# A change to a kernel

A Trainium2 kernel in Tile. Each change is traced through the code before it is run; then its result is given, and at the end why.

## The inputs

From the reference program:

~~~python
D_MODEL = 1024
BATCH = 1
SEQ = 1024
DEPTH = 1
D_MIX = D_MODEL
M_HEADS = 4
M_DH = 96
M_W = M_HEADS * M_DH
M_CHUNK = 64
M_CONV = 4
A_HEADS = 6
A_KV = 2
A_DH = 64
A_W = A_HEADS * A_DH
A_KVW = A_KV * A_DH
WINDOW = 128
S_HEADS = 4
S_DH = 64
S_W = S_HEADS * S_DH
S_BLOCK = 128
EPS = 1e-6
SPLITS = (M_W, M_W, M_HEADS, M_HEADS, M_W,
          A_W, A_KVW, A_KVW, A_W,
          S_W, S_W, S_W, S_W)
N_IN = int(sum(SPLITS))
OFFSETS = tuple(int(o) for o in np.cumsum(SPLITS)[:-1])
N_META = 16
D_CONV = D_MODEL
CONV_WIDTH = 31
N_HEADS = 8
HEAD_DIM = 128
N_KV_HEADS = 2
N_IDX_HEADS = 8
IDX_DIM = 64
TOPK_MAX = 256
D_FF = 2816
FFN_CONV_WIDTH = 3
ROPE_THETA = 10000.0
Q_BLOCK = 128
META_BONUS = 1e30
COLS = (
    2 * D_CONV,
    N_HEADS * HEAD_DIM,
    N_KV_HEADS * HEAD_DIM,
    N_KV_HEADS * HEAD_DIM,
    N_IDX_HEADS * IDX_DIM,
    IDX_DIM,
    N_IDX_HEADS,
    2 * D_MODEL,
)
D_IN_PROJ = sum(COLS)
_drawn_inputs = setup_inputs
def setup_inputs(seed=0):
    out = dict(first_inputs(seed))
    for name, value in second_inputs(seed + 1).items():
        if name != "x":
            out[name + "_2"] = value
    return out
def setup_inputs(seed=0):
    import zlib
    import numpy as np
    out = dict(_drawn_inputs(seed))
    spreads = {}
    factors = {'g_post': 2.927,
     'm_conv_b': 6.033,
     'm_b_i': 64.0,
     'm_norm_g': 4.487,
     'm_skip': 6.975,
     'a_sinks': 41.068,
     'conv_ln_g_2': 2.883,
     'conv_ln_b_2': 23.974,
     'conv_dw_b_2': 8.0,
     'ffn_dw_b_2': 8.0}
    for name, (base, spread) in spreads.items():
        noise = np.random.default_rng([zlib.crc32(name.encode()), seed]).standard_normal(out[name].shape)
        drawn = base * np.exp(spread * noise) if base else spread * noise
        out[name] = __import__('jax').numpy.asarray(drawn.astype(out[name].dtype))
    for name, factor in factors.items():
        out[name] = (out[name] * factor).astype(out[name].dtype)
    return out
~~~

## The kernel

This version passes the check below. Parts that the changes do not touch are left out, as marked.

~~~python
from contextlib import ExitStack
import numpy as np
import concourse.bacc as _bacc
import concourse.bass as bass
import concourse.tile as tile
from concourse import mybir
from concourse._compat import with_exitstack
from concourse.bass_utils import run_bass_kernel_spmd
F32 = mybir.dt.float32
F32R = mybir.dt.float32r
BF16 = mybir.dt.bfloat16
U16 = mybir.dt.uint16
I32 = mybir.dt.int32
AF = mybir.ActivationFunctionType
OP = mybir.AluOpType
AX = mybir.AxisListType
PSUM = bass.MemoryType.PSUM
DRAM = bass.MemoryType.DRAM
P = 128
D = 1024
T = 1024
NM = 16
L = T + NM
EPS = 1e-6
BIG = 1e30
DFF = 2816
HT = 512
NU = 45
NT2 = 7
NHF = 6
NLT = 3
NSB = 11
NCV = 4
NDQ = 4
UW = 544
HW = (528, 512)
CH = ((0, 0, 264), (0, 264, 528), (1, 0, 256), (1, 256, 512))
WCOLS = 1056
A_PERM = [0, 3, 1, 4, 2, 5]
VEC = (
    ("c", 8), ("b_mod", 24), ("g_pre", 8), ("g_post", 8), ("m_conv_w", 12), ("m_conv_b", 3),
    ("m_norm_g", 3), ("m_skip", 3), ("m_b_i", 1), ("m_b_f", 1), ("a_sinks", 6),
    ("mix_norm_g", 8), ("conv_ln_g", 8), ("conv_ln_b", 8), ("conv_dw_w", 248), ("conv_dw_b", 8),
    ("ffn_norm_g", 8), ("ffn_dw_w", 132), ("ffn_dw_b", 44), ("final_norm_g", 8),
)
VOFF = {}
_o = 0
for _n, _w in VEC:
    VOFF[_n] = (_o, _w)
    _o += _w
NVEC = _o
def lay_features(v):
    return np.ascontiguousarray(v.reshape(-1, P).T)
def lay_taps(w):
    t, c = w.shape
    return np.ascontiguousarray(w.reshape(t, c // P, P).transpose(2, 1, 0).reshape(P, -1))
def lay_weight(w):
    k, n = w.shape
    return np.ascontiguousarray(w.reshape(k // P, P, n // P, P).transpose(2, 1, 0, 3))
def lay_moving(w, per):
    k, n = w.shape
    return np.ascontiguousarray(w.reshape(k // (P * per), per, P, n).transpose(0, 2, 1, 3))
def shape_constants():
    i = np.arange(P)
    r = i[:, None]
    c = i[None, :]
    ident = (r == c).astype(np.float32)
    ones = np.ones((P, P), np.float32)
    strict = np.where(c < r, 0.0, -BIG).astype(np.float32)
    tri_t = np.where(r <= c, 0.0, BIG).astype(np.float32)
    causal = np.where(c <= r, 0.0, -BIG).astype(np.float32)
    cap = np.where(c <= r, 3.4e38, -3.0e38).astype(np.float32)
    s = np.arange(2 * P)[None, :]
    rel = P + r - s
    band = (rel >= 0) & (rel < P)
    slopes = 2.0 ** (-8.0 * np.arange(1, 7) / 6)
    swa = [np.where(band, -(np.float32(slopes[h]) * rel.astype(np.float32)), -BIG) for h in range(6)]
    first = np.zeros((P, P), np.float32)
    first[:, 0:NM] = np.where(i[None, 0:NM] <= i[:, None] % NM, 0.0, -BIG)
    return np.ascontiguousarray(np.concatenate([ident, ones, strict, tri_t, causal, cap, first], 1)), \
        np.ascontiguousarray(np.stack(swa, 1).astype(np.float32))
def rope_tables():
    pos = np.arange(L, dtype=np.float32)
    out = []
    for half in (64, 32):
        inv = (10000.0 ** (-np.arange(half) / half)).astype(np.float32)
        ang = (pos[:, None] * inv[None, :]).astype(np.float32)
        cos, sin = np.cos(ang).T, np.sin(ang).T
        reps = P // (2 * half)
        out.append(np.concatenate([cos, cos] * reps, 0))
        out.append(np.concatenate([-sin, sin] * reps, 0))
    return np.ascontiguousarray(np.stack(out, 1).astype(np.float32))
class Kernel:
    def __init__(self, ctx, tc, io, out, dbg=None):
        self.ctx, self.tc, self.nc, self.io, self.out, self.dbg = ctx, tc, tc.nc, io, out, dbg
    def pool(self, name, bufs, space=None):
        kw = {} if space is None else {"space": space}
        return self.ctx.enter_context(self.tc.tile_pool(name=name, bufs=bufs, **kw))
    def setup(self):
        nc = self.nc
        self.cp = self.pool("cp", 1)
        self.wp = self.pool("wp", 1)
        self.up = self.pool("up", NU)
        self.pp = self.pool("pp", 1, PSUM)
        self.t2, self.stat = self.t2_main, self.tp
        self.dp = self.pool("dp", 1, DRAM)
        self.vec = self.cp.tile([P, NVEC], F32, name="vec")
        nc.sync.dma_start(self.vec, self.io["vec"])
        d = lambda n, shape: self.dp.tile(shape, F32, name=n)
        self.sgd, self.yd = d("sgd", [2, 8, P, HT]), d("yd", [2, 8, P, HT])
        self.sd = [d(f"sd{f}", [8, P, HW[f]]) for f in range(2)]
        self.qid, self.kd, self.qd = d("qid", [4, P, L]), d("kd", [2, P, L]), d("qd", [8, P, L])
        self.mkd = self.dp.tile([8, P, L], BF16, name="mkd")
        self.ud, self.mbd = (d(n, [8, P, L]) for n in ("ud", "mbd"))
        self.gd, self.cvd, self.od = d("gd", [16, P, L]), d("cvd", [8, P, L]), d("od", [8, P, L])
        self.h2, self.s2, self.h3 = {}, {}, {}
        self.bits = self.cp.tile([P, 33], I32, name="bits")
        nc.sync.dma_start(self.bits, self.io["bits"])
        self.cst = self.cp.tile([P, 7, P], F32, name="cst")
        nc.sync.dma_start(self.cst, self.io["cst"].rearrange("p (a b) -> p a b", b=P))
        self.ident, self.ones, self.strict, self.tri_t, self.causal, self.cap = (self.cst[:, i] for i in range(6))
    def v(self, name, j=0, n=1):
        o, w = VOFF[name]
        return self.vec[:, o + j:o + j + n]
    def unit(self, shape, dt=F32, name="u"):
        return self.up.tile(list(shape), dt, name=name, tag="unit", bufs=NU)
    def cv(self, n, name, dt=F32):
        return self.up.tile([P, UW], dt, name=name, tag="cv", bufs=NCV)[:, :n]
    def dq(self, n, name, dt=F32):
        w = UW if dt not in (BF16, U16) else 2 * UW
        return self.up.tile([P, w], dt, name=name, tag="dq", bufs=NDQ)[:, :n]
    def hf(self, n, name, dt=F32):
        return self.up.tile([P, 264], dt, name=name, tag="hf", bufs=NHF)[:, :n]
    def sb(self, n, name, dt=F32):
        return self.up.tile([P, UW], dt, name=name, tag="sb", bufs=NSB)[:, :n]
    def mm(self, n):
        t = self.pp.tile([P, 512], F32, name="mm", tag="mm", bufs=2)
        return t[:, :n]
    def sc(self, n=512):
        t = self.pp.tile([P, 512], F32, name="sc", tag="sc", bufs=2)
        return t[:, :n]
    def tp(self, n=512):
        t = self.pp.tile([P, 512], F32, name="tp", tag="tp", bufs=2)
        return t[:, :n]
    def ot(self, n=512):
        t = self.pp.tile([P, 512], F32, name="ot", tag="ot", bufs=2)
        return t[:, :n]
    def split(self, hi, lo, x, eng=None):
        self.nc.scalar.activation(hi, x, AF.Copy)
        (eng or self.nc.vector).tensor_sub(lo, x, hi.bitcast(F32))
    def load_w(self, dram, a, b, eng=None):
        raw, hi, lo = (
            self.wp.tile([P, WCOLS], dt, name=n, tag=n, bufs=bufs)[:, :a * b].rearrange("p (a b) -> p a b", b=b)
            for n, dt, bufs in (("wraw", F32, 2), ("whi", F32R, 3), ("wlo", F32R, 3)))
        self.nc.sync.dma_start(raw, dram)
        self.split(hi, lo, raw, eng or self.nc.gpsimd)
        return hi, lo
    def gemm(self, ps, w, xs, lo, hi):
        wh, wl = w
        n, last = 0, 3 * len(xs) - 1
        for k, (xh, xl) in enumerate(xs):
            for a, b in ((wh, xh), (wh, xl), (wl, xh)):
                self.nc.tensor.matmul(ps, a[:, k], b[:, lo:hi], start=n == 0, stop=n == last)
                n += 1
    def rsqrt(self, y, ms, t):
        nc = self.nc
        nc.scalar.activation(y, ms, AF.Ln)
        nc.scalar.activation(y, y, AF.Exp, scale=-0.5)
        nc.vector.tensor_tensor(t, y, y, op=OP.mult)
        nc.vector.scalar_tensor_tensor(t, t, -0.5, ms, op0=OP.mult, op1=OP.mult)
        nc.vector.scalar_tensor_tensor(y, t, 1.5, y, op0=OP.add, op1=OP.mult)
    def sigmoid(self, out, x):
        nc = self.nc
        nc.scalar.activation(out, x, AF.Exp, scale=-1.0)
        nc.scalar.activation(out, out, AF.Ln, bias=1.0)
        nc.scalar.activation(out, out, AF.Exp, scale=-1.0)
    def lt(self, n=512, name="lt", p=P):
        return self.up.tile([P, UW], F32, name=name, tag="lt", bufs=NLT)[:p, :n]
    def t2_main(self, n=512, name="t2", p=P):
        return self.up.tile([P, UW], F32, name=name, tag="t2", bufs=NT2)[:p, :n]
    def rstd(self, acc, count):
        nc = self.nc
        n = acc.shape[-1]
        y, t, ms = self.t2(n, "rs_y"), self.t2(n, "rs_t"), self.t2(n, "rs_ms")
        for o in range(0, n, 512):
            e = min(n, o + 512)
            ps = self.stat(e - o)
            nc.tensor.matmul(ps, self.ones, acc[:, o:e], start=True, stop=True)
            nc.vector.tensor_scalar(ms[:, o:e], ps, 1.0 / count, EPS, op0=OP.mult, op1=OP.add)
        self.rsqrt(y, ms, t)
        return y
    def sumsq(self, tiles):
        nc = self.nc
        acc = None
        for t in tiles:
            n = t.shape[-1]
            if acc is None:
                acc = self.t2(n, "ss_acc")
                nc.scalar.activation(acc, t, AF.Square)
            else:
                sq = self.t2(n, "ss_sq")
                nc.scalar.activation(sq, t, AF.Square)
                nc.vector.tensor_tensor(acc, acc, sq, op=OP.add)
        return acc
    def stream(self, src, n, name):
        for k in range(8):
            t = self.t2(n, name)
            self.nc.sync.dma_start(t, src(k))
            yield t
    def mod_part(self, g):
        nc = self.nc
        ps = self.tp(8)
        for j in range(8):
            for i in range(2):
                w = self.unit([P, 4, P], name="wmod")
                nc.sync.dma_start(w, self.io["w_mod"][8 * g + j][:, 4 * i:4 * i + 4])
                for k in range(4):
                    nc.tensor.matmul(ps[:, j:j + 1], w[:, k], self.ca[:, 4 * i + k:4 * i + k + 1],
                                     start=i + k == 0, stop=i + k == 4)
        nc.vector.tensor_tensor(self.mod[:, 8 * g:8 * g + 8], ps, self.v("b_mod", 8 * g, 8), op=OP.add)
    def x_in(self, f):
        return lambda k: self.io["xT"][k][:, HT * f:HT * f + HT]
    def norm_in(self, f):
        nc = self.nc
        if f == 0:
# ... lines 226 to 233 left out
            self.ga = self.cp.tile([P, 8], F32, name="ga")
# ... lines 235 to 251 left out
    def start(self):
        nc = self.nc
        nc.scalar.preload_act_table_set("natural_log_exp_and_others")
        self.ca = self.cp.tile([P, 8], F32, name="ca")
        self.sigmoid(self.ca, self.v("c", 0, 8))
        nc.vector.tensor_tensor(self.ca, self.ca, self.v("c", 0, 8), op=OP.mult)
        self.mod = self.cp.tile([P, 24], F32, name="mod")
        self.h = {}
        self.norm_in(0)
    def proj(self, f, j):
        w = self.load_w(self.io["w_in1"][j], 8, P)
        ps = self.mm(HT)
        self.gemm(ps, w, self.h[f], 0, HT)
        return ps
    def v_group(self, f, g, n, evac):
        nc = self.nc
        w = [self.load_w(self.io[f"w_v{g}"][i], 4, n) for i in range(2)]
        for b in range(4):
            ps = self.mm(n)
            m = 0
            s = slice(P * b, P * b + P)
# ... lines 273 to 278 left out
    def mlstm_in(self, f):
# ... lines 280 to 319 left out
        g["ift"] = self.mp.tile([P, 2, 4, 4], F32, name="ift", bufs=2)
# ... lines 321 to 325 left out
        def evac1(b, ps):
            nc.scalar.activation(g["v1"][b][:, 0:2, 0:96], ps[:, 0:192].rearrange("p (h e) -> p h e", h=2), AF.Copy)
            nc.vector.tensor_copy(flat[b][:, 194:258], ps[:, 192:256])
            nc.vector.tensor_copy(g["ift"][:, :, b], ps[:, 256:264].rearrange("p (g h) -> p g h", g=2))
        def evac2(b, ps):
            nc.vector.tensor_copy(flat[b][:, 258:290], ps[:, 0:32])
            nc.vector.tensor_copy(flat[b][:, 291:387], ps[:, 32:128])
            nc.scalar.activation(self.av[f][:, b], ps[:, 128:256], AF.Copy)
        self.v_group(f, 1, 264, evac1)
        self.v_group(f, 2, 256, evac2)
    def mlstm(self, f):
# ... lines 337 to 341 left out
        li, lf, b, a, cm, mt, wi, em, ws, tmp = (t[0:16, P * i:P * i + P] for t in pairs for i in range(2))
        ps = self.tp(256)
        nc.tensor.transpose(ps[0:16, 0:P], g["ift"][:, 0].rearrange("p c h -> p (c h)"), ident)
        nc.tensor.transpose(ps[0:16, P:2 * P], g["ift"][:, 1].rearrange("p c h -> p (c h)"), ident)
# ... lines 346 to 353 left out
        nc.vector.tensor_tensor_scan(cm, a, a, -3.0e38, op0=OP.max, op1=OP.bypass)
        pr = self.tp(64)
        nc.tensor.matmul(pr[0:1, 0:16], b[:, 127:128], ident[0:16, 0:16], start=True, stop=True)
        nc.tensor.matmul(pr[0:1, 16:32], cm[:, 127:128], ident[0:16, 0:16], start=True, stop=True)
        row = mp.tile([1, 6, 16], F32, name="g_row")
        nc.vector.tensor_copy(row[:, 0:2].rearrange("p a b -> p (a b)"), pr[0:1, 0:32])
        grow, arow, mnext, mprev, mlast, carry = (row[:, i] for i in range(6))
        mfin = mp.tile([1, 4], F32, name="g_mfin", bufs=2)
        for h in range(4):
            nc.vector.tensor_tensor_scan(mnext[:, h:16:4], arow[:, h:16:4], grow[:, h:16:4],
                                         self.mfin[:, h:h + 1] if f else 0.0, op0=OP.max, op1=OP.add)
        if f:
            nc.vector.tensor_copy(mprev[:, 0:4], self.mfin)
        else:
            nc.vector.memset(mprev[:, 0:4], 0.0)
        nc.vector.tensor_copy(mprev[:, 4:16], mnext[:, 0:12])
        nc.vector.tensor_copy(mfin, mnext[:, 12:16])
        self.mfin = mfin
        nc.vector.tensor_tensor(mlast, mprev, arow, op=OP.max)
        nc.vector.tensor_sub(carry, mprev, mlast)
        nc.scalar.activation(carry, carry, AF.Exp)
        pc = self.tp(64)
        nc.tensor.matmul(pc[0:16, 0:1], mprev, ones[0:1, 0:1], start=True, stop=True)
        nc.tensor.matmul(pc[0:16, 1:2], mlast, ones[0:1, 0:1], start=True, stop=True)
        nc.tensor.matmul(pc[0:96, 32:48], ones[0:1, 0:96], carry, start=True, stop=True)
        col = mp.tile([16, 2], F32, name="g_col")
        nc.vector.tensor_copy(col[:, 0:1], pc[0:16, 0:1])
        nc.vector.tensor_scalar(col[:, 1:2], pc[0:16, 1:2], -1.0, None, op0=OP.mult)
        carb = mp.tile([96, 16], F32, name="carb")
        nc.vector.tensor_copy(carb, pc[0:96, 32:48])
        nc.vector.tensor_scalar(mt, cm, col[:, 0:1], None, op0=OP.max)
        nc.scalar.activation(wi, mt, AF.Exp, scale=-1.0, bias=col[:, 0:1])
        nc.vector.tensor_tensor(tmp, b, mt, op=OP.add)
        nc.scalar.activation(em, tmp, AF.Exp, scale=-1.0)
        nc.scalar.activation(ws, a, AF.Exp, bias=col[:, 1:2])
        pt = self.tp(64)
        for i, t in enumerate((a, wi, em, ws)):
            nc.tensor.transpose(pt[:, 16 * i:16 * i + 16], t, ident[0:16, 0:16])
        tk = mp.tile([P, 4, 16], F32, name="g_tk")
        nc.vector.tensor_copy(tk.rearrange("p a b -> p (a b)"), pt)
        a_t, wi_t, em_t, ws_t = (tk[:, i] for i in range(4))
        num = []
        for c in range(4):
            ci = 4 * f + c
            r = slice(4 * c, 4 * c + 4)
            s = slice(P * c, P * c + P)
            qp, kp = self.sc(), self.sc()
            q3, k3 = (t[0:96].rearrange("p (h t) -> p h t", h=4) for t in (qp, kp))
            tok = self.tp(384).rearrange("p (h e) -> p h e", h=4)
            for h in range(4):
                nc.tensor.matmul(q3[:, h], wqk[0][:, h], cuh[h][:, s], start=True, stop=True)
            for h in range(4):
                nc.tensor.matmul(k3[:, h], wqk[1][:, h], cuh[h][:, s], start=True, stop=True)
            for h in range(4):
                nc.tensor.matmul(tok[:, h], cuh[h][:, s], wqk[1][:, h], start=True, stop=True)
            q = self.t2(512, "m_q", 96).rearrange("p (h t) -> p h t", h=4)
            k = self.t2(512, "m_k", 96).rearrange("p (h t) -> p h t", h=4)
            kt = self.t2(384, "m_kt").rearrange("p (h t) -> p h t", h=4)
            nc.scalar.activation(q, q3, AF.Copy, scale=96 ** -0.5)
            nc.vector.tensor_copy(k, k3)
            nc.scalar.activation(kt, tok, AF.Copy)
            mb = self.sc().rearrange("p (h t) -> p h t", h=4)
            for h in range(4):
                nc.tensor.matmul(mb[:, h], ident[0:16, 4 * c + h:4 * c + h + 1].to_broadcast([16, P]), mt,
                                 start=True, stop=True)
            w = self.t2(512, "m_w").rearrange("p (h t) -> p h t", h=4)
            for h in range(4):
                nc.vector.scalar_tensor_tensor(w[:, h], mb[:, h], a_t[:, 4 * c + h:4 * c + h + 1], self.tri_t,
                                               op0=OP.subtract, op1=OP.max)
            nc.scalar.activation(w, w, AF.Exp, scale=-1.0)
            st = self.sc().rearrange("p (h t) -> p h t", h=4)
            for h in range(4):
                nc.tensor.matmul(st[:, h], k[:, h], q[:, h], start=True, stop=True)
            nc.vector.tensor_tensor(w, st, w, op=OP.mult)
            v1 = g["v1"][c]
            nm = self.unit([P, 4, 97], name="num")
            num.append(nm)
            p2 = self.ot(388).rearrange("p (h e) -> p h e", h=4)
            for h in range(4):
                nc.tensor.matmul(p2[:, h], w[:, h], v1[:, h], start=True, stop=True)
            if ci:
                p1 = self.ot(388).rearrange("p (h e) -> p h e", h=4)
                for h in range(4):
                    nc.tensor.matmul(p1[:, h], q[:, h], self.ct[:, h], start=True, stop=True)
                nc.vector.tensor_tensor(nm, p1, wi_t[:, r].unsqueeze(2).to_broadcast([P, 4, 97]), op=OP.mult)
                nc.vector.tensor_tensor(nm, nm, p2, op=OP.add)
            else:
                nc.vector.tensor_copy(nm, p2)
            if ci < 7:
                vw = self.t2(388, "m_vw").rearrange("p (h t) -> p h t", h=4)
                nc.gpsimd.tensor_tensor(vw, v1, ws_t[:, r].unsqueeze(2).to_broadcast([P, 4, 97]), op=OP.mult)
                pc2 = self.ot(388)[0:96].rearrange("p (h e) -> p h e", h=4)
                for h in range(4):
                    nc.tensor.matmul(pc2[:, h], kt[:, h], vw[:, h], start=True, stop=True)
                nct = mp.tile([96, 4, 97], F32, name="m_ct", bufs=2)
                if ci:
                    nc.vector.tensor_tensor(nct, self.ct, carb[:, r].unsqueeze(2).to_broadcast([96, 4, 97]), op=OP.mult)
                    nc.vector.tensor_tensor(nct, nct, pc2, op=OP.add)
                else:
                    nc.vector.tensor_copy(nct, pc2)
                self.ct = nct
        d, t, ss, y = (mp.tile([P, 16], F32, name=n) for n in ("mo_d", "mo_t", "mo_s", "mo_y"))
        for i, nm in enumerate(num):
            den = nm[:, :, 96]
            nc.vector.scalar_tensor_tensor(d[:, 4 * i:4 * i + 4], den, -1.0, den, op0=OP.mult, op1=OP.max)
            sq = self.t2(384, "mo_sq").rearrange("p (h e) -> p h e", h=4)
            nc.vector.tensor_tensor(sq, nm[:, :, 0:96], nm[:, :, 0:96], op=OP.mult)
            nc.vector.tensor_reduce(ss[:, 4 * i:4 * i + 4], sq, axis=AX.X, op=OP.add)
        nc.vector.tensor_tensor(d, d, em_t, op=OP.max)
        nc.vector.reciprocal(d, d)
        nc.vector.tensor_tensor(ss, ss, d, op=OP.mult)
        nc.vector.tensor_tensor(ss, ss, d, op=OP.mult)
        nc.vector.tensor_scalar(ss, ss, 1.0 / 96, EPS, op0=OP.mult, op1=OP.add)
        self.rsqrt(y, ss, t)
        nc.vector.tensor_tensor(y, y, d, op=OP.mult)
        hm = []
        for i, nm in enumerate(num):
            o = self.t2(384, "mo_h")
            nc.vector.tensor_tensor(o.rearrange("p (h e) -> p h e", h=4), nm[:, :, 0:96],
                                    y[:, 4 * i:4 * i + 4].unsqueeze(2).to_broadcast([P, 4, 96]), op=OP.mult)
            hm.append(o)
        for j in range(3):
            ps = self.tp()
            for i in range(4):
                nc.tensor.transpose(ps[:, P * i:P * i + P], hm[i][:, P * j:P * j + P], self.ident)
            yt = self.y[f][j] = self.unit([P, HT], name="ym")
            nc.vector.scalar_tensor_tensor(yt, ps, self.v("m_norm_g", j), g["cu"][j], op0=OP.mult, op1=OP.add)
    def stick_in(self, f):
        nc = self.nc
        for j in range(4):
            ps = self.proj(f, 3 + j)
            t = self.unit([P, HT], name="sqk")
            nc.scalar.activation(t, ps, AF.Copy, scale=0.125 if j < 2 else 1.0)
            (self.sq if j < 2 else self.sk)[f, j % 2] = t
        for i in range(2):
            self.sv[f, i] = self.unit([P, 2, 256], name="sv")
        self.v_group(f, 3, 256, lambda b, ps: nc.vector.tensor_copy(self.sv[f, b // 2][:, b % 2], ps))
    def stick(self, f):
        nc = self.nc
        n = 0
        for j in range(2):
            self.y[f][6 + j] = self.unit([P, HT], name="ys")
        for i in range(4 * f, 4 * f + 4):
            W = P * (i + 1)
            parts = [(p, min(W, p + 512)) for p in range(0, W, 512)]
            for h in range(4):
                rows = slice(64 * (h % 2), 64 * (h % 2) + 64)
                zz, ll, at = [], [], []
                for p0, p1 in parts:
                    z, l = (self.sb(p1 - p0, nm) for nm in ("sb_z", "sb_l"))
                    ps = self.sc(p1 - p0)
                    nc.tensor.matmul(ps, self.sq[f, h // 2][rows, P * (i - 4 * f):P * (i - 4 * f) + P],
                                     self.sk[p0 // 512, h // 2][rows, 0:p1 - p0], start=True, stop=True)
                    e = p1 - p0 - (P if p1 == W else 0)
                    if e:
                        nc.scalar.activation(z[:, 0:e], ps[:, 0:e], AF.Copy)
                    if p1 == W:
                        nc.vector.tensor_tensor(z[:, e:], ps[:, e:], self.strict, op=OP.add)
                    nc.vector.tensor_scalar(l, z, 40.0, None, op0=OP.min)
                    nc.scalar.activation(l, l, AF.Exp)
                    nc.scalar.activation(l, l, AF.Ln, bias=1.0)
                    nc.vector.tensor_tensor(l, l, z, op=OP.max)
                    zz.append(z)
                    ll.append(l)
                init = 0.0
                for z, l in list(zip(zz, ll))[::-1]:
                    nc.vector.tensor_tensor_scan(l[:, ::-1], l[:, ::-1], l[:, ::-1], init, op0=OP.add, op1=OP.bypass)
                    init = l[:, 0:1]
                    nc.vector.tensor_sub(z, z, l)
                    nc.scalar.activation(z, z, AF.Exp)
                for z, t in zip(zz, ll):
                    w = z.shape[-1]
                    ps = self.tp(w)
                    for b in range(w // P):
                        nc.tensor.transpose(ps[:, P * b:P * b + P], z[:, P * b:P * b + P], self.ident)
# ... lines 529 to 533 left out
                    at.append(t)
                po = self.ot(P)
                for b in range(i + 1):
                    nc.tensor.matmul(po[rows], self.sv[b // 4, b // 2 % 2][:, b % 2, 64 * h:64 * h + 64],
                                     at[b // 4][:, P * (b % 4):P * (b % 4) + P], start=b == 0, stop=b == i)
                nc.vector.tensor_copy(self.y[f][6 + h // 2][rows, P * (i - 4 * f):P * (i - 4 * f) + P], po[rows])
    def swa_in(self, f):
        for j in range(4):
            ps = self.proj(f, 7 + j)
            t = self.unit([P, HT], name="aqk")
            self.nc.scalar.activation(t, ps, AF.Copy, scale=0.125 if j < 3 else 1.0)
            self.aq[f, j] = t
    def swa(self, f):
# ... lines 547 to 551 left out
        for n in range(4 * f, 4 * f + 4):
            blocks = [b for b in (n - 1, n) if b >= 0]
            nb = len(blocks)
            W = P * nb
            q0 = P * (n - 4 * f)
            sm = [self.unit([P, 2, W], name="a_s") for _ in range(3)]
            mx, nm, l, es = (mp.tile([P, 6], F32, name=i, bufs=2) for i in ("a_mx", "a_nm", "a_l", "a_es"))
# ... lines 559 to 579 left out
            for h in range(6):
                t = sm[h % 3][:, h // 3]
                nc.gpsimd.tensor_scalar(t, t, l[:, h:h + 1], 1.0, op0=OP.mult, op1=OP.mult)
            po = self.ot(384)
            for kv in range(2):
                rows = slice(64 * kv, 64 * kv + 64)
                pts = []
                for o in range(nb):
                    ps = self.tp(384)
                    for j in range(3):
                        nc.tensor.transpose(ps[:, P * j:P * j + P], sm[j][:, kv, P * o:P * o + P], self.ident)
# ... lines 591 to 600 left out
    def gates(self, f):
        nc = self.nc
        for j in range(8):
            ps = self.proj(f, 11 + j)
            t, g = self.t2(HT, "sg"), self.t2(HT, "sg2")
            nc.scalar.activation(g, ps, AF.Copy)
            self.sigmoid(t, g)
            nc.gpsimd.tensor_tensor(t, t, g, op=OP.mult)
            nc.sync.dma_start(self.sgd[f, j], t)
    def gate_y(self, f):
        nc = self.nc
        for j in range(8):
            y = self.y[f][j]
            sg = self.t2(HT, "sgl")
            nc.sync.dma_start(sg, self.sgd[f, j])
            nc.gpsimd.tensor_tensor(y, y, sg, op=OP.mult)
            nc.sync.dma_start(self.yd[f, j], y)
    def block1(self):
# ... lines 619 to 621 left out
        self.halo = mp.tile([P, 3, 3], F32, name="halo")
# ... lines 623 to 629 left out
        for f in range(2):
# ... lines 631 to 638 left out
            if not f:
                self.norm_in(1)
                self.mod_part(2)
                self.gpo = self.cp.tile([P, 8], F32, name="gpo")
# ... lines 643 to 645 left out
    def w_out(self, f):
# ... lines 647 to 654 left out
        o = NM if f == 0 else 0
        st = []
        for n in range(8):
            w = self.load_w(self.io["w_out"][n], 8, P)
            ps = self.mm(HT)
            self.gemm(ps, w, yy, 0, HT)
            y = self.unit([P, HW[f]], name="st")
            nc.scalar.activation(y[:, o:], ps, AF.Copy)
            st.append(y)
        rs = self.rstd(self.sumsq([t[:, o:] for t in st]), D)
        for n in range(8):
            s = st[n]
            x = self.t2(HT, "xr")
            nc.sync.dma_start(x, self.io["xT"][n][:, HT * f:HT * f + HT])
# ... lines 669 to 673 left out
            if self.dbg:
                self.dbg(f"stream{f}", n, s)
        rs = self.rstd(self.sumsq(st), D)
        self.h2[f] = []
        for n in range(8):
            hi, lo = self.unit([P, HW[f]], F32R, name="h2h"), self.unit([P, HW[f]], F32R, name="h2l")
            nc.vector.scalar_tensor_tensor(st[n], st[n], self.v("mix_norm_g", n), rs, op0=OP.mult, op1=OP.mult)
            self.split(hi, lo, st[n], nc.gpsimd if n % 2 else nc.vector)
            self.h2[f].append((hi, lo))
    def proj2(self, j, evac):
        w = self.load_w(self.io["w_in2"][j], 8, P)
        for f, lo, hi in CH:
            ps = self.mm(hi - lo)
            self.gemm(ps, w, self.h2[f], lo, hi)
            evac(f, lo, hi, ps)
    def rope_tabs(self, kind):
        nc = self.nc
        self.rt = []
        for f in range(2):
            cs = [self.unit([P, HW[f]], name="rt") for _ in range(2)]
            for i in range(2):
                nc.sync.dma_start(cs[i], self.io["rope"][:, 2 * kind + i, HW[0] * f:HW[0] * f + HW[f]])
            self.rt.append(cs)
# ... lines 697 to 709 left out
    def proj2h(self, j, f, evac):
        w = self.load_w(self.io["w_in2"][j], 8, P)
        for _, lo, hi in [c for c in CH if c[0] == f]:
            ps = self.mm(hi - lo)
            self.gemm(ps, w, self.h2[f], lo, hi)
            evac(f, lo, hi, ps)
    def indexer(self, f):
        nc = self.nc
        if not f:
# ... lines 719 to 721 left out
            self.vm = self.mp.tile([NM, 256], F32, name="vm")
            self.wix = self.mp.tile([P, 8, 8], F32, name="wix")
        kx = self.kx[f] = (self.unit([P, HW[f]], F32R, name="kxh"), self.unit([P, HW[f]], F32R, name="kxl"))
        def evac_k(f, lo, hi, ps):
            r = self.rope(32, f, lo, hi, ps)
            self.split(kx[0][:, lo:hi], kx[1][:, lo:hi], r, nc.gpsimd)
        def evac_q(j):
            def go(f, lo, hi, ps):
                r = self.rope(32, f, lo, hi, ps)
                nc.sync.dma_start(self.qid[j, :, HW[0] * f + lo:HW[0] * f + hi], r)
            return go
# ... lines 733 to 739 left out
    def values2(self, f):
        nc = self.nc
        w = [self.load_w(self.io["w_v4"][i], 4, 264) for i in range(2)]
        for b in range(4 * f - (f == 0), 4 * f + 4):
            s = slice(0, NM) if b < 0 else slice(NM * (1 - f) + P * (b - 4 * f), NM * (1 - f) + P * (b - 4 * f) + P)
            ps = self.mm(264)[:NM if b < 0 else P]
            m = 0
            for k, (hh, hl) in enumerate(self.h2[f]):
# ... lines 748 to 796 left out
    def topk(self):
        nc, mp = self.nc, self.mp
        pre, cand, tb, xm, acc, rej = (mp.tile([P, 7], I32, name=n) for n in ("tk_p", "tk_c", "tk_t", "tk_x", "tk_a", "tk_r"))
        low, lc, above, pf, sg, of = (mp.tile([P, 7], F32, name=n) for n in ("tk_l", "tk_lc", "tk_ab", "tk_pf", "tk_sg", "tk_of"))
        cnt = mp.tile([P, 2, 7], F32, name="tk_n")
# ... lines 802 to 807 left out
        slots = []
        for i in range(6):
            u = self.unit([P, 2, 528], U16, name="tk_h") if i < 4 else \
                self.up.tile([P, 2, 528], U16, name="tk_h", tag="cv", bufs=NCV)
# ... lines 812 to 820 left out
        def count(th, kind):
            for (i, p), k in key.items():
                j = self.mp.tile([P, 528], BF16, name="tk_j", bufs=1)[:, :k.shape[-1]]
                nc.vector.tensor_scalar(j, k.bitcast(kind), th[:, i - 1:i], 0.0, op0=OP.is_ge, op1=OP.add,
                                        accum_out=cnt[:, p, i - 1:i])
            nc.vector.tensor_tensor(cnt[:, 0], cnt[:, 0], cnt[:, 1], op=OP.add)
        def bit(b):
            return bits[:, b:b + 1].to_broadcast([P, 7])
# ... lines 829 to 854 left out
        left = mp.tile([P, 7], F32, name="tk_left")
# ... lines 856 to 865 left out
        need = mp.tile([P, 7], F32, name="tk_need")
# ... lines 867 to 870 left out
        for i in range(1, 8):
# ... lines 872 to 882 left out
            for p, x in enumerate(self.score[i]):
                n = x.shape[-1]
                eq = mp.tile([P, 528], BF16, name="tk_j", bufs=1)[:, :n]
# ... lines 886 to 895 left out
    def qkv2(self):
        nc = self.nc
        def evac(dst, j):
            def go(f, lo, hi, ps):
                r = self.rope(64, f, lo, hi, ps)
                nc.sync.dma_start(dst[j, :, HW[0] * f + lo:HW[0] * f + hi], r)
            return go
        for j in range(2):
            self.proj2(5 + j, evac(self.kd, j))
        for j in range(8):
            self.proj2(7 + j, evac(self.qd, j))
    def gates2(self, f):
        nc = self.nc
        def evac(j):
            def go(f, lo, hi, ps):
                t = self.hf(hi - lo, "g2")
                self.sigmoid(t, ps)
                nc.sync.dma_start(self.gd[j, :, HW[0] * f + lo:HW[0] * f + hi], t)
            return go
        for j in range(16):
            self.proj2h(31 + j, f, evac(j))
    def conv_in(self):
        nc = self.nc
        for j in range(8):
            w = [self.load_w(self.io["w_in2"][15 + 8 * g + j], 8, P) for g in (1, 0)]
            for f, lo, hi in CH:
                pg = self.mm(hi - lo)
                self.gemm(pg, w[0], self.h2[f], lo, hi)
                sg = self.hf(hi - lo, "cv_s")
                self.sigmoid(sg, pg)
                pa = self.mm(hi - lo)
                self.gemm(pa, w[1], self.h2[f], lo, hi)
                ua = self.hf(hi - lo, "cv_u")
# ... lines 929 to 931 left out
    def conv2(self, j, f):
        nc = self.nc
        n = 512 + 2 * (1 - f)
        c0 = 498 if f else 0
        t, acc = self.cv(n + 30, "cv"), self.cv(n, "cva")
        if f:
            nc.sync.dma_start(t, self.ud[j, :, c0:c0 + n + 30])
        else:
            nc.vector.memset(t[:, 0:16], 0.0)
            nc.sync.dma_start(t[:, 16:], self.ud[j, :, 0:528])
        tap = lambda i: self.v("conv_dw_w", 31 * j + i)
        nc.vector.tensor_scalar(acc, t[:, 30:30 + n], tap(30), self.v("conv_dw_b", j), op0=OP.mult, op1=OP.add)
        for i in range(30):
            nc.vector.scalar_tensor_tensor(acc, t[:, i:i + n], tap(i), acc, op0=OP.mult, op1=OP.add)
        c1 = 528 if f else 14
        nc.sync.dma_start(self.cvd[j, :, c1:c1 + n], acc)
        if self.dbg and "dw" in self.dbg.want:
            nc.sync.dma_start(self.dbg.want["dw"][j, :, c1:c1 + n], acc)
    def keys2(self, f):
        nc = self.nc
        if not f:
            self.kk = [{}, {}]
        for g in range(2):
            t = self.t2(HW[f], "kr")
            nc.sync.dma_start(t, self.kd[g, :, HW[0] * f:HW[0] * f + HW[f]])
            hi, lo = self.unit([P, HW[f]], F32R, name="kh"), self.unit([P, HW[f]], F32R, name="kl")
            self.split(hi, lo, t, nc.gpsimd)
            self.kk[g][f] = (hi, lo)
    def dsa_first(self):
        nc, mp = self.nc, self.mp
        sc = 128 ** -0.5
        for g in range(2):
            q = mp.tile([P, 4, NM], F32, name="f_q", bufs=2)
            nc.sync.dma_start(q, self.qd[4 * g:4 * g + 4, :, 0:NM].rearrange("h p t -> p h t"))
            qh, ql = (mp.tile([P, 4 * NM], F32R, name=n, bufs=2) for n in ("f_qh", "f_ql"))
# ... lines 967 to 971 left out
            lg = mp.tile([64, NM], F32, name="f_l", bufs=2)
            st = mp.tile([64, 3], F32, name="f_s", bufs=2)
            nc.vector.tensor_tensor_reduce(lg, ps, self.cst[0:64, 6, 0:NM], scale=1.0, scalar=-3.0e38,
                                           op0=OP.add, op1=OP.max, accum_out=st[:, 0:1])
            nc.vector.tensor_scalar(st[:, 1:2], st[:, 0:1], -sc, None, op0=OP.mult)
            nc.scalar.activation(lg, lg, AF.Exp, scale=sc, bias=st[:, 1:2], accum_out=st[:, 2:3])
            nc.vector.reciprocal(st[:, 2:3], st[:, 2:3])
            nc.vector.tensor_scalar(lg, lg, st[:, 2:3], None, op0=OP.mult)
            pt = self.tp(64)[0:NM]
            nc.tensor.transpose(pt, lg, self.ident[0:64, 0:64])
            p = mp.tile([NM, 64], F32, name="f_p", bufs=2)
            nc.vector.tensor_copy(p, pt)
            po = self.ot(64)
            nc.tensor.matmul(po, self.vm[:, P * g:P * g + P], p, start=True, stop=True)
            o = mp.tile([P, 4, NM], F32, name="f_o", bufs=2)
            nc.vector.tensor_copy(o, po.rearrange("p (h t) -> p h t", h=4))
            nc.sync.dma_start(self.od[4 * g:4 * g + 4, :, 0:NM].rearrange("h p t -> p h t"), o)
    def dsa(self, i):
        nc, mp = self.nc, self.mp
        sc = 128 ** -0.5
# ... lines 992 to 996 left out
        for g in range(2):
# ... lines 998 to 1002 left out
            mx, nm, l = (mp.tile([P, 4, 2], F32, name=n, bufs=2) for n in ("d_mx", "d_nm", "d_l"))
            pr = mp.tile([P, 4, 2], F32, name="d_p", bufs=2)
# ... lines 1005 to 1029 left out
            for h in range(4):
                for t in lgs[h]:
                    nc.vector.tensor_scalar(t, t, l[:, h, 0:1], None, op0=OP.mult)
            po = self.ot()
            for b in range(-1, i + 1):
                f = 0 if b < 4 else 1
                lo = 0 if b < 0 else NM * (1 - f) + P * (b - 4 * f)
                n = NM if b < 0 else P
                ps = self.tp()
                for h in range(4):
                    nc.tensor.transpose(ps[0:n, P * h:P * h + P], lgs[h][f][:, lo:lo + n], self.ident)
# ... lines 1041 to 1051 left out
    def load_split(self, src, f, name):
        nc = self.nc
        out = []
        for k in range(8):
            t = self.t2(HW[f], name)
            nc.sync.dma_start(t, src[k, :, HW[0] * f:HW[0] * f + HW[f]])
            hi, lo = self.unit([P, HW[f]], F32R, name=name + "h"), self.unit([P, HW[f]], F32R, name=name + "l")
            self.split(hi, lo, t)
            out.append((hi, lo))
        return out
    def layer_norm(self, f):
        nc = self.nc
        o = 14 if f == 0 else 0
        n = HW[f] - o
        xs = []
        for k in range(8):
            t = self.unit([P, n], name="ln")
            nc.sync.dma_start(t, self.cvd[k, :, HW[0] * f + o:HW[0] * f + HW[f]])
            xs.append(t)
        acc = self.t2(n, "ln_s")
        nc.vector.tensor_tensor(acc, xs[0], xs[1], op=OP.add)
        for k in range(2, 8):
            nc.vector.tensor_tensor(acc, acc, xs[k], op=OP.add)
        mean = self.t2(n, "ln_m")
        for a in range(0, n, 512):
            e = min(n, a + 512)
            ps = self.stat(e - a)
            nc.tensor.matmul(ps, self.ones, acc[:, a:e], start=True, stop=True)
            nc.vector.tensor_scalar(mean[:, a:e], ps, 1.0 / D, None, op0=OP.mult)
        for k in range(8):
            nc.vector.tensor_tensor(xs[k], xs[k], mean, op=OP.subtract)
        rs = self.rstd(self.sumsq(xs), D)
        out = []
        for k in range(8):
            nc.vector.tensor_tensor(xs[k], xs[k], rs, op=OP.mult)
            nc.scalar.activation(xs[k], xs[k], AF.Identity, scale=self.v("conv_ln_g", k), bias=self.v("conv_ln_b", k))
            sg = self.t2(n, "ln_g")
            self.sigmoid(sg, xs[k])
            nc.gpsimd.tensor_tensor(xs[k], xs[k], sg, op=OP.mult)
            hi, lo = self.unit([P, HW[f]], F32R, name="lnh"), self.unit([P, HW[f]], F32R, name="lnl")
            if o:
                nc.scalar.activation(hi[:, 0:o], self.cst[:, 6, 64:64 + o], AF.Copy)
                nc.scalar.activation(lo[:, 0:o], self.cst[:, 6, 64:64 + o], AF.Copy)
            self.split(hi[:, o:], lo[:, o:], xs[k])
            out.append((hi, lo))
        return out
    def load_h(self, src, f, lo, hi, name):
        t = self.hf(hi - lo, name)
        self.nc.sync.dma_start(t, src[:, HW[0] * f + lo:HW[0] * f + hi])
        return t
    def gemm_half(self, name, xs, f, evac):
        for n in range(8):
            w = self.load_w(self.io[name][n], 8, P)
            for _, lo, hi in [c for c in CH if c[0] == f]:
                ps = self.mm(hi - lo)
                self.gemm(ps, w, xs, lo, hi)
                evac(n, lo, hi, ps)
    def merge_conv(self, f, ln):
        nc = self.nc
        def evac(n, lo, hi, ps):
            sg = self.load_h(self.gd[n], f, lo, hi, "ga")
            nc.vector.tensor_tensor(sg, ps, sg, op=OP.mult)
            nc.sync.dma_start(self.mbd[n, :, HW[0] * f + lo:HW[0] * f + hi], sg)
        self.gemm_half("pw_out", ln, f, evac)
    def merge_attn(self, f, oo):
        nc = self.nc
        self.mg = []
        def evac(n, lo, hi, ps):
            sg = self.load_h(self.gd[8 + n], f, lo, hi, "gb")
            mb = self.load_h(self.mbd[n], f, lo, hi, "mb")
            if lo == 0:
                self.mg.append(tuple(self.unit([P, HW[f]], F32R, name=i) for i in ("mgh", "mgl")))
            h, l = self.mg[n]
            nc.vector.tensor_tensor(sg, ps, sg, op=OP.mult)
            nc.vector.tensor_tensor(sg, sg, mb, op=OP.add)
            self.split(h[:, lo:hi], l[:, lo:hi], sg)
        self.gemm_half("w_o", oo, f, evac)
# ... lines 1129 to 1131 left out
        def evac(n, lo, hi, ps):
            if lo == 0:
                s = self.cv(HW[f], "s2") if n % 4 == 3 else self.unit([P, HW[f]], name="s2")
                nc.sync.dma_start(s, self.sd[f][n])
                self.s2[f].append(s)
            s = self.s2[f][n][:, lo:hi]
            nc.vector.tensor_tensor(s, s, ps, op=OP.add)
            if self.dbg and f"s2_{f}" in self.dbg.want:
                nc.sync.dma_start(self.dbg.want[f"s2_{f}"][n, :, lo:hi], s)
        self.gemm_half("w_merge", self.mg, f, evac)
    def ffn_in(self, f):
        nc = self.nc
        self.h3[f] = []
        o = 14 if f == 0 else 0
        rs = self.rstd(self.sumsq([t[:, o:] for t in self.s2[f]]), D)
        for n in range(8):
            hi, lo = self.unit([P, 514], F32R, name="h3h"), self.unit([P, 514], F32R, name="h3l")
            t = self.t2(HW[f] - o, "h3t")
            nc.vector.scalar_tensor_tensor(t, self.s2[f][n][:, o:], self.v("ffn_norm_g", n), rs, op0=OP.mult, op1=OP.mult)
            if f:
                for a, b in zip((hi, lo), self.h3[0][n]):
                    nc.scalar.activation(a[:, 0:2], b[:, 512:514].bitcast(F32), AF.Copy)
            self.split(hi[:, 2 * f:], lo[:, 2 * f:], t)
            self.h3[f].append((hi, lo))
    def ffn_group(self, ps_, fs):
        nc = self.nc
        ms, wd = [], []
        for p in ps_:
            w = [self.load_w(self.io["ffn_up"][22 * i + p], 8, P, nc.vector) for i in range(2)]
            mh = {f: (self.sb(512, "mh", F32R), self.sb(512, "ml", F32R)) for f in fs}
            for f in fs:
                for c in range(2):
                    ab = []
                    for i in range(2):
                        ps = self.mm(258)
                        self.gemm(ps, w[i], self.h3[f], 256 * c, 256 * c + 258)
                        t = self.t2(256, "fa")
                        tap = lambda k: self.v("ffn_dw_w", 3 * (22 * i + p) + k)
                        nc.scalar.activation(t, ps[:, 2:258], AF.Identity, scale=tap(2),
                                             bias=self.v("ffn_dw_b", 22 * i + p))
                        for k in (1, 0):
                            nc.vector.scalar_tensor_tensor(t, ps[:, k:k + 256], tap(k), t, op0=OP.mult, op1=OP.add)
                        ab.append(t)
                    nc.scalar.activation(ab[0], ab[0], AF.Silu)
                    nc.vector.tensor_tensor(ab[0], ab[0], ab[1], op=OP.mult)
                    s = slice(256 * c, 256 * c + 256)
                    self.split(mh[f][0][:, s], mh[f][1][:, s], ab[0])
            ms.append(mh)
            wd.append(self.load_w(self.io["ffn_down"][p], 8, P, nc.vector))
        last = 3 * len(ms) - 1
        for n in range(8):
            for f in fs:
                ps = self.tp()
                m = 0
                for (wh, wl), mh in zip(wd, ms):
                    xh, xl = mh[f]
                    for a, b in ((wh, xh), (wh, xl), (wl, xh)):
                        nc.tensor.matmul(ps, a[:, n], b, start=m == 0, stop=m == last)
                        m += 1
                s = self.s2[f][n][:, NM * (1 - f):]
                nc.vector.tensor_tensor(s, s, ps, op=OP.add)
    def final(self, f):
        nc = self.nc
        tl = [t[:, NM * (1 - f):] for t in self.s2[f]]
        rs = self.rstd(self.sumsq(tl), D)
        for n in range(8):
            nc.vector.scalar_tensor_tensor(tl[n], tl[n], self.v("final_norm_g", n), rs, op0=OP.mult, op1=OP.mult)
            nc.sync.dma_start(self.out[n][:, HT * f:HT * f + HT], tl[n])
    def block2(self):
        for f in range(2):
            self.indexer(f)
        self.rope_tabs(0)
        self.topk()
        self.qkv2()
        self.conv_in()
        self.keys2(0)
        self.dsa_first()
        for i in range(4):
            self.dsa(i)
        self.gates2(0)
        for j in range(8):
            self.conv2(j, 0)
        self.keys2(1)
        for i in range(4, 8):
            self.dsa(i)
        self.gates2(1)
        for j in range(8):
            self.conv2(j, 1)
        self.t2, self.stat = self.lt, self.mm
        self.merge_conv(0, self.layer_norm(0))
        self.merge_attn(0, self.load_split(self.od, 0, "o"))
        ln = self.layer_norm(1)
        self.merge_out(0)
        oo = self.load_split(self.od, 1, "o")
        self.merge_conv(1, ln)
        self.merge_attn(1, oo)
        self.ffn_in(0)
        self.merge_out(1)
        self.t2 = self.t2_main
        self.ffn_group((0, 1), (0,))
        self.t2 = self.lt
        self.ffn_in(1)
        self.t2 = self.t2_main
        self.ffn_group((0, 1), (1,))
        for g in range(2, 22, 2):
            self.ffn_group((g, g + 1), (0, 1))
        for f in range(2):
            self.final(f)
@with_exitstack
def body(ctx, tc, io, out, dbg=None):
    k = Kernel(ctx, tc, io, out, dbg)
    k.setup()
    with tc.tile_pool(name="mp1", bufs=1) as k.mp:
        k.block1()
        for f in range(2):
            k.w_out(f)
    with tc.tile_pool(name="mp2", bufs=1) as k.mp:
        k.block2()
def layout(a):
    g = {k: np.asarray(v) for k, v in a.items()}
    io = {}
    io["xT"] = np.ascontiguousarray(g["x"][0].T).reshape(8, P, T)
    io["metaT"] = np.ascontiguousarray(g["meta_tokens_2"].T.reshape(8, P, NM).transpose(1, 0, 2))
    pad = lambda v: np.tile(v, 32)[:, None]
    parts = {
        "c": lay_features(g["c"][0]), "b_mod": lay_features(g["b_mod"][0]), "g_pre": lay_features(g["g_pre"][0]),
        "g_post": lay_features(g["g_post"][0]), "m_conv_w": lay_taps(g["m_conv_w"][0]),
        "m_conv_b": lay_features(g["m_conv_b"][0]), "m_norm_g": lay_features(g["m_norm_g"][0]),
        "m_skip": lay_features(g["m_skip"][0]), "m_b_i": pad(g["m_b_i"][0]), "m_b_f": pad(g["m_b_f"][0]),
        "a_sinks": np.tile(g["a_sinks"][0][None], (P, 1)), "mix_norm_g": lay_features(g["mix_norm_g_2"][0]),
        "conv_ln_g": lay_features(g["conv_ln_g_2"][0]), "conv_ln_b": lay_features(g["conv_ln_b_2"][0]),
        "conv_dw_w": lay_taps(g["conv_dw_w_2"][0]), "conv_dw_b": lay_features(g["conv_dw_b_2"][0]),
        "ffn_norm_g": lay_features(g["ffn_norm_g_2"][0]), "ffn_dw_w": lay_taps(g["ffn_dw_w_2"][0]),
        "ffn_dw_b": lay_features(g["ffn_dw_b_2"][0]), "final_norm_g": lay_features(g["final_norm_g_2"]),
    }
    io["vec"] = np.ascontiguousarray(np.concatenate([parts[n] for n, _ in VEC], 1))
    io["cst"], io["swab"] = shape_constants()
    io["rope"] = rope_tables()
    io["w_mod"] = lay_weight(g["w_mod"][0])
    w = g["w_in"][0]
    o = np.cumsum([0, 384, 384, 4, 4, 384, 384, 128, 128, 384, 256, 256, 256, 256])
    mu, mv, mi, mf, mz, aq, ak, av, az, sq, sk, sv, sz = (w[:, o[i]:o[i + 1]] for i in range(13))
    perm = lambda m: np.concatenate([m[:, 64 * h:64 * h + 64] for h in A_PERM], 1)
    io["w_in1"] = lay_weight(np.concatenate([mu, sq, sk, perm(aq), ak, mz, perm(az), sz], 1))
    io["w_v1"] = lay_moving(np.concatenate([mv[:, 0:256], mi, mf], 1), 4)
    io["w_v2"] = lay_moving(np.concatenate([mv[:, 256:384], av], 1), 4)
    io["w_v3"] = lay_moving(sv, 4)
    io["m_wqk"] = np.ascontiguousarray(np.stack([g["m_wq"][0], g["m_wk"][0]], 0).transpose(2, 0, 1, 3))
    wo = g["w_out"][0]
    rows = [wo[0:384]] + [wo[384 + 64 * h:448 + 64 * h] for h in A_PERM] + [wo[768:1024]]
    io["w_out"] = lay_weight(np.concatenate(rows, 0))
    bits = [1 << b for b in range(31)] + [-(1 << 31), -1]
    io["bits"] = np.ascontiguousarray(np.tile(np.array(bits, np.int32)[None], (P, 1)))
    w = g["w_in_2"][0]
    o = np.cumsum([0, 2048, 1024, 256, 256, 512, 64, 8, 2048])
    u, q, k, v, qi, ki, wi, gt = (w[:, o[i]:o[i + 1]] for i in range(8))
    io["w_in2"] = lay_weight(np.concatenate([qi, ki, ki, k, q, u, gt], 1))
    io["w_v4"] = lay_moving(np.concatenate([v, wi], 1), 4)
    io["w_o"], io["pw_out"] = lay_weight(g["attn_w_o_2"][0]), lay_weight(g["conv_pw_out_2"][0])
    io["w_merge"], io["ffn_up"] = lay_weight(g["w_merge_out_2"][0]), lay_weight(g["ffn_up_2"][0])
    io["ffn_down"] = np.ascontiguousarray(g["ffn_down_2"][0].reshape(22, P, 8, P))
    return io
def kernel(**inputs):
    io = layout(inputs)
    nc = _bacc.Bacc("TRN2", target_bir_lowering=False, num_devices=1)
    aps = {
        n: nc.dram_tensor(f"in_{n}_dram", a.shape, mybir.dt.from_np(a.dtype), kind="ExternalInput").ap()
        for n, a in io.items()
    }
    out = nc.dram_tensor("out_0_dram", (8, P, T), F32, kind="ExternalOutput").ap()
    with tile.TileContext(nc) as tc:
        body(tc, aps, out)
    r = run_bass_kernel_spmd(nc, [{f"in_{n}_dram": a for n, a in io.items()}], core_ids=[0])
    return np.ascontiguousarray(r.results[0]["out_0_dram"].reshape(D, T).T)[None]
~~~

## The check

Each version is built for the chip and then run in the instruction-level simulator with its race detector on. The run must end, and the outputs must be finite and agree with the reference within bounds. A version can fail by a data race, a semaphore race, a deadlock, NaN or inf, wrong values, a read of memory that it has not written, or a refusal by the build. The simulator fills memory that was never written with NaN and refuses most reads of bytes that still belong to an earlier tile. Tile gives a tile its slot at its first write; tiles of one tag take their slots in the order in which the code first writes them, while other ready work may be reordered; a deadlock over slots is found when the kernel is built. The race detector takes semaphore waits and drains, with what follows from them, as order. Queue order serves between TensorE's matmuls and transposes, except in the row-tile case below; on another engine it does not order a compute instruction's write after an earlier compute instruction's read, whatever the distance. It also counts as data races, when nothing orders them, two engines on one PSUM bank and 32-partition quadrant, reads included; two matmuls from different row tiles of one tiling mode into one bank and quadrant; and two Pool instructions in which different Q7 cores both read or both write the same 16 partitions, the cores being counted from each operand's start partition. A wait on an engine's compute instruction covers its earlier compute instructions. Most reads of SBUF or PSUM bytes last written under another tensor's name are refused, padding included.

## Change 1, to the kernel above

~~~diff
--- before.py
+++ after.py
@@ -102,7 +102,7 @@
         self.wp = self.pool("wp", 1)
         self.up = self.pool("up", NU)
         self.pp = self.pool("pp", 1, PSUM)
-        self.t2, self.stat = self.t2_main, self.tp
+        self.t2, self.stat = self.t2_main, self.st
         self.dp = self.pool("dp", 1, DRAM)
         self.vec = self.cp.tile([P, NVEC], F32, name="vec")
         nc.sync.dma_start(self.vec, self.io["vec"])
@@ -142,8 +142,11 @@
     def tp(self, n=512):
         t = self.pp.tile([P, 512], F32, name="tp", tag="tp", bufs=2)
         return t[:, :n]
+    def st(self, n=512):
+        t = self.pp.tile([P, 512], F32, name="st", tag="st", bufs=1)
+        return t[:, :n]
     def ot(self, n=512):
-        t = self.pp.tile([P, 512], F32, name="ot", tag="ot", bufs=2)
+        t = self.pp.tile([P, 512], F32, name="ot", tag="ot", bufs=1)
         return t[:, :n]
     def split(self, hi, lo, x, eng=None):
         self.nc.scalar.activation(hi, x, AF.Copy)
@@ -1217,7 +1220,7 @@
         self.gates2(1)
         for j in range(8):
             self.conv2(j, 1)
-        self.t2, self.stat = self.lt, self.mm
+        self.t2, self.stat = self.lt, self.st
         self.merge_conv(0, self.layer_norm(0))
         self.merge_attn(0, self.load_split(self.od, 0, "o"))
         ln = self.layer_norm(1)
~~~

### Trace

1. The diff, hunk by hunk.
   - `setup`: `self.stat` becomes `self.st` in place of `self.tp`.
   - New `st` method: PSUM tag "st", `bufs=1`, shape [128, 512] F32, one bank. `ot`: tag "ot" goes from `bufs=2` to `bufs=1`.
   - `block2`: before `layer_norm(0)`, `self.stat` becomes `self.st` in place of `self.mm`.

2. Does the name `st` resolve? `self.t2, self.stat = self.t2_main, self.st` binds a method of `Kernel`. The printed code uses `st` elsewhere only as a local: `st = self.sc()...` in `mlstm`, `st = []` in `w_out`, `st = mp.tile([64, 3]...)` in `dsa_first`. None is an attribute. `self.stat(e - o)` returns `t[:, :n]`, as `tp` and `mm` do. The name resolves.

3. PSUM space. Each tile is 512 × 4 = 2048 bytes per partition, exactly one bank. Before: mm 2 + sc 2 + tp 2 + ot 2 = 8 banks. After: mm 2 + sc 2 + tp 2 + st 1 + ot 1 = 8 banks. The total equals the 8 banks of a partition, so space is no ground for refusal.

4. Can the single "st" slot block? In `rstd`, each trip does `ps = self.stat(e - o)`, one matmul with `start=True, stop=True`, then `nc.vector.tensor_scalar(ms[:, o:e], ps, ...)`. For n = 528 the trips are 0..512 and 512..528. The second matmul needs the first tile released, which needs only the first `tensor_scalar`. That reader needs only its own matmul and the `ms` slot. Tile 2 thus waits on an earlier, independent reader. `layer_norm` has the same shape with `mean[:, a:e]`. No two "st" tiles are live together, and each matmul has `start=True`, so old written-bits in the bank do not matter. This side closes.

5. Next, the "ot" slot, at its users. `stick`: `po = self.ot(P)` is filled over b = 0..i and read by one `tensor_copy` into `self.y`. The next head's `po` follows that copy. `dsa_first`: `po = self.ot(64)`, one matmul, one `tensor_copy(o, ...)`. One tile is live at a time in both. In `swa` and `dsa`, `po` is allocated once per block or group; their accumulation and evacuation lines are partly left out, and nothing is claimed for them.

6. `mlstm`, first trip, f = 0, c = 0, so ci = 0. `p2 = self.ot(388)` is written by four matmuls over h. `if ci:` is false, so `nc.vector.tensor_copy(nm, p2)` reads it. Then ci < 7: `pc2 = self.ot(388)[0:96]...` takes the slot after that copy. It is read by `nc.vector.tensor_copy(nct, pc2)`. The trip can complete with one slot.

7. `mlstm`, second trip, c = 1, ci = 1. The lines in order:
   - `nc.tensor.matmul(p2[:, h], w[:, h], v1[:, h], ...)` for four heads: p2 takes the only "ot" slot once the earlier pc2 is released.
   - `p1 = self.ot(388)`, then `nc.tensor.matmul(p1[:, h], q[:, h], self.ct[:, h], ...)`: the first write of p1 asks for an "ot" slot.
   - `nc.vector.tensor_tensor(nm, p1, wi_t...)` reads p1.
   - `nc.vector.tensor_tensor(nm, nm, p2, op=OP.add)` is the last read of p2.

   Are p2 and p1 live at the same time? Yes: p2 is written before p1 and read after p1 has been read.

8. Could reordering free the slot? Tiles of one tag are first written in code order, so p2 is seated before p1. p2's release depends on all its accessors, the add included. The add reads `nm`, which the multiply writes, and that multiply reads p1. The multiply needs p1's four matmuls, and the first of these needs p2's slot. The cycle is p1 matmul → release of p2 → add → multiply → p1 matmul. Every edge is a data dependence or the slot itself, so no schedule breaks it. The former second buffer held p1.

9. Does execution reach this? `ci = 4 * f + c` is a Python integer, and trips c = 1, 2, 3 of f = 0 and all four of f = 1 take the `if ci:` branch. The last trip, ci = 7, skips pc2 but still has both p2 and p1. The loop is fully unrolled at trace time. `block1`'s call of `mlstm` sits in left-out lines, but `self.y[f][j]` for the mixer's first three tiles comes from there and `gate_y` reads all eight.

10. Remaining place: moving `stat` off "mm" in `block2` leaves "mm" with its 2 slots for `gemm_half`. No operand changes engine or memory, since the statistics matmul still writes PSUM and VectorE still reads it.

11. Weighing: the space total and the "st" tag hold. The "ot" tag is one slot short wherever p2 and p1 overlap, certain on every schedule, first at ci = 1. It is met while slots are assigned at build, before any numeric or race check could run. The forecast is a deadlock over the "ot" slot.

Verdict before the run: it deadlocks (chance of passing: 2 in 100).

### Result

The version deadlocked.

~~~text
DeadlockException: Deadlock detected!
Tile ot_1566 (needed by I-1567, InstMatmult from kernel.py::440) is waiting for a slot of tag 'ot' (without tag= or offset=, a tile's tag is its name) of pool 'pp' (bufs=1); all of that tag's slots are held by ot_1561.
Tile m_q_1659 (needed by I-1662, InstActivation from kernel.py::415) is waiting for a slot of tag 't2' of pool 'up' (bufs=7); all of that tag's slots are held by m_kt_1539, m_kt_1600, m_q_1537, m_q_1598, m_vw_1573, m_vw_1634, m_w_1609.
Tile sc_1665 (needed by I-1666, InstMatmult from kernel.py::420) is waiting for a slot of tag 'sc' (without tag= or offset=, a tile's tag is its name) of pool 'pp' (bufs=2); all of that tag's slots are held by sc_1644, sc_1645.
Tile mm_1837 (needed by I-1838, InstMatmult from kernel.py::166) is waiting for a slot of tag 'mm' (without tag= or offset=, a tile's tag is its name) of pool 'pp' (bufs=2); all of that tag's slots are held by mm_1771, mm_1804.
Tile whi_2446 (needed by I-2449, InstActivation from kernel.py::152) is waiting for a slot of tag 'whi' (without tag= or offset=, a tile's tag is its name) of pool 'wp' (bufs=3); all of that tag's slots are held by whi_1832, whi_1865, whi_2407.
Tile wraw_2523 (needed by I-2526, InstDMACopy from kernel.py::158) is waiting for a slot of tag 'wraw' (without tag= or offset=, a tile's tag is its name) of pool 'wp' (bufs=2); all of that tag's slots are held by wraw_2445, wraw_2484.
If the tiles on a line above must be live at the same time, raise bufs= for their tag or give some of them another tag.
  line 1305, in kernel: with tile.TileContext(nc) as tc:
~~~

## Trying a fix

Steps 7 and 8 found it: `ot_1561` is `p2`, holding the one "ot" slot, and `ot_1566` is `p1`, whose first matmul I-1567 waits. A repair must seat `p1` elsewhere; "sc" keeps the statistics bank dedicated and adds no bank.

~~~diff
--- before.py
+++ after.py
@@ -436,5 +436,5 @@
                 nc.tensor.matmul(p2[:, h], w[:, h], v1[:, h], start=True, stop=True)
             if ci:
-                p1 = self.ot(388).rearrange("p (h e) -> p h e", h=4)
+                p1 = self.sc(388).rearrange("p (h e) -> p h e", h=4)
                 for h in range(4):
                     nc.tensor.matmul(p1[:, h], q[:, h], self.ct[:, h], start=True, stop=True)
~~~

In each trip `p1` follows `qp`, `kp`, `mb` and `st` in "sc". It takes the slot of `mb`, whose readers need no `p1`, and leaves after the multiply, so the cycle is gone. The 388 columns fit one bank and the total stays at 8. The next trip's `kp` merely waits for that multiply. What remains is a second live "ot" tile in left-out lines of `swa` or `dsa`, which is unlikely. Chance of passing: 92 in 100.

The patched version passed the check.

The run confirms that moving `p1` cures the fault and that one "ot" slot serves every left-out user of it; the version was not run on a chip. The change stays whole. "A repair must seat `p1` elsewhere" is too strict: seating `p2` in another tag, or copying `p2` out of PSUM before the first write of `p1`, would also break the cycle. "In each trip" is false: `if ci:` leaves `p1` out at ci = 0, so seven of the eight trips have it. What is given up is overlap: the next trip's `kp` waits for `p1`'s multiply.

## Why change 1 failed

The rule that decides the case is in the message: tiles of one tag that must be live at the same time need that many slots of it. In the kernel before the change, "ot" had `bufs=2`, and the second slot held p1 while p2 waited for its last reader. The waits on the other tags are likely work queued behind this one.

On a chip. The build stops while the instructions are being ordered, so no program exists and nothing reaches a chip.

The trace in hindsight. Steps 7 and 8 decided the verdict and hold: step 7 finds p2 and p1 live together, and step 8 closes the cycle with data dependences and the slot alone. Recounted, step 3's total is right: 2 + 2 + 2 + 1 + 1 = 8 banks.

Steps 5 and 9 touched left-out lines and said so. Step 5 does not carry the verdict; step 9 does, since the cycle needs the `ci` branch to be traced. The result confirms that the `ci` branch is reached. The patched version passes with "st" at one slot, which the printed code uses only for the statistics, and with one "ot" slot for `stick`, `swa`, `dsa_first` and `dsa`. That agrees with step 4 and settles what step 5 left open, for this check.

To carry over. When a change lowers `bufs` of a shared tag, look in every user for tiles of that tag whose release depends on a use of a later tile of the same tag. Such tiles and the later one must be live together and need a slot each. A tile whose last use comes later in the code, but does not depend on the later tile, whether by data, slots or a fixed order, only makes that tile wait. An unchanged bank total of 8 does not show that each tag has enough slots.
